# A change to a kernel

A Trainium2 kernel in raw Bass. Each change is traced through the code before it is run; then its result is given, and at the end why.

## The inputs

From the reference program:

~~~python
D_MODEL = 1024
BATCH = 1
SEQ = 256
DEPTH = 1
GRID_W = 64
CTX_LEN = 256
FNET_DIM = 512
FNET_GROUPS = 4
FNET_GROUP_DIM = FNET_DIM // FNET_GROUPS
HG_DIM = 512
HG_HEADS = 4
HG_HEAD_DIM = HG_DIM // HG_HEADS
HG_CHUNK = 16
D_FF = 2816
CONV_K = 3
N_MOD = 6
EPS = 1e-6
OFF_FNET = 0
OFF_Q = OFF_FNET + FNET_DIM
OFF_FF = OFF_Q + HG_DIM
OFF_FB = OFF_FF + HG_DIM
OFF_I = OFF_FB + HG_DIM
OFF_G = OFF_I + HG_DIM
OFF_GA = OFF_G + HG_DIM
OFF_GB = OFF_GA + D_MODEL
IN_DIM = OFF_GB + D_MODEL
CHUNK = 64
N_PREV_CHUNKS = 8
BAND = N_PREV_CHUNKS + 1
D_MIX = D_MODEL
HEAD_DIM = 64
ATTN_WIDTH = D_MIX // 2
N_ATTN_HEADS = ATTN_WIDTH // HEAD_DIM
CONV_WIDTH = D_MIX // 4
POOL_WIDTH = D_MIX - ATTN_WIDTH - CONV_WIDTH
POOL_WINDOWS = (2, 4, 8, 16)
N_POOL_GROUPS = len(POOL_WINDOWS)
POOL_GROUP = POOL_WIDTH // N_POOL_GROUPS
REL_CLIP = 128
D_IN = 3 * ATTN_WIDTH + 3 * CONV_WIDTH + POOL_WIDTH
D_FF_2 = 4 * D_MODEL
NEG_INF = -1e30
_drawn_inputs = setup_inputs
def setup_inputs(seed=0):
    out = dict(first_inputs(seed))
    for name, value in second_inputs(seed + 1).items():
        if name != "x":
            out[name + "_2"] = value
    return out
def setup_inputs(seed=0):
    import zlib
    import numpy as np
    out = dict(_drawn_inputs(seed))
    spreads = {}
    factors = {'ctx': 8.0,
     'c_ctx': 8.0,
     'hg_lb': 8.0,
     'hg_onorm_g': 4.155,
     'ffn_conv_b': 7.899,
     'q_norm_g_2': 8.0,
     'k_norm_g_2': 8.0,
     'rel_bias_2': 6.403}
    for name, (base, spread) in spreads.items():
        noise = np.random.default_rng([zlib.crc32(name.encode()), seed]).standard_normal(out[name].shape)
        drawn = base * np.exp(spread * noise) if base else spread * noise
        out[name] = jnp.asarray(drawn.astype(out[name].dtype))
    for name, factor in factors.items():
        out[name] = (out[name] * factor).astype(out[name].dtype)
    return out
~~~

## The kernel

This version passes the check below. Parts that the changes do not touch are left out, as marked.

~~~python
import numpy as np
import concourse.bass as bass
from concourse import mybir
F32 = mybir.dt.float32
F32R = mybir.dt.float32r
U8 = mybir.dt.uint8
ALU = mybir.AluOpType
ACT = mybir.ActivationFunctionType
AX = mybir.AxisListType
P = 128
T = 256
D = 1024
KT = D // P
# ... lines 14 to 35 left out
def chunk_plan():
# ... lines 37 to 46 left out
    for i in range(22):
        plan.append(("ffn_up", i, 2048))
# ... lines 49 to 58 left out
def weight_tables():
    plan = chunk_plan()
    place = {(name, i): n for n, (name, i, _) in enumerate(plan)}
    split = [(name, i) for name, i, _ in plan if name not in ("ada_p", "ada_hi")]
    turn = {key: q for q, key in enumerate(split)}
    by_pool, by_dve, both = [], [], []
# ... lines 65 to 71 left out
    lo_marks = [[(who, int(at[q])) for who, by, at in (("lo_pool", by_pool, pool_at), ("lo_dve", by_dve, dve_at))
                 if by[q]] for q in range(len(split))]
    return plan, place, split, turn, by_pool, by_dve, both, lo_marks
def product_tables(split):
    ends, groups, claimed, emptied = {}, 0, {}, []
    for name, i in split:
        n = {"w_a": 2, "w_b": 2}.get(name, 1)
        if name == "w_in" and 2 <= i < 8 or (name, i) in (("w_out", 3), ("w_out_2", 3)):
            n = 2
        if (name, i) in (("ffn_down", 10), ("w_mlp2", 15)):
            n = 4
        groups += n
        ends[name, i] = groups
        if name == "w_in":
            e = ([("q_done", i + 1)] if i < 2 else [("f_sig", 2 * i - 3), ("f_sig", 2 * i - 2)] if i < 6 else
                 [("v_done", 2 * i - 11), ("v_done", 2 * i - 10)] if i < 8 else [("fu_done", i - 7)] if i < 10 else
                 [("sg_done", i - 9)] if i < 12 else [("ga_done", i - 11)] if i < 16 else [("gb_done", i - 15)])
        elif name in ("w_a", "w_b"):
            e = [(f"gate_{name[2]}", 2 * i + 1), (f"gate_{name[2]}", 2 * i + 2)]
        elif name in ("w_out", "w_out_2"):
            x = "x1" if name == "w_out" else "x3"
            e = [(x, 2 * i + 2)] if i < 3 else [(x, 7), (x, 8)]
        elif name == "ffn_up":
            e = [("conv", 16 * i + 16)]
        elif name == "w_in_2":
            e = [("proj", i + 1)] if i < 4 else [("val_2", 2 * i - 6)] if i < 6 else [("proj", i - 1)]
        elif name == "w_mlp1":
            e = [("relu", i + 1)]
        else:
            e = []
        claimed[name, i] = len(emptied)
        emptied += e
    return ends, claimed, emptied
MISC = [(f"c{n}", "c_silu", n + 1) for n in range(4)]
MISC += [("ada0", "shift_row", 1), ("colx", "rms_in", 1), ("ada1", "shift_row", 2), ("mod0", "mod", 3),
         ("mod1", "mod", 6), ("ada2", "shift_row", 3), ("ada3", "shift_row", 4), ("mod2", "mod", 9),
         ("mod3", "mod", 12), ("colc", "rms_in", 2), ("rowc", "h1_mul", 16)]
MISC += [(f"ctx_t{n}", "ktt", n + 1) for n in range(4)] + [(f"diag{n}", "diag_out", n + 1) for n in range(2)]
MISC += [(f"lev{n}", "lev_out", n + 1) for n in range(4)] + [(f"state{n}", "st_done", n + 1) for n in range(2)]
MISC += [(f"lev{n}", "lev_out", n + 1) for n in (4, 5)] + [(f"dft1{n}", "t1_done", 2 * n + 2) for n in range(2)]
MISC += [(f"lev{n}", "lev_out", n + 1) for n in range(6, 14)]
MISC += [(f"dft2{n}", "yf_fold", 2 * n + 2) for n in range(2)] + [(f"wide{n}", "wide_out", n + 1) for n in range(2)]
MISC += [(f"out{n}", "on_done", n + 1) for n in range(2)] + [("rdo_col", "rdo_rms", 1)]
MISC += [(f"rdo_row{n}", "rdo_gain", 2 * n + 2) for n in range(2)] + [("col1", "rms_x", 1)]
MISC2 = [("rows2", "rr_done", 2), ("qkc0", "qk_rms", 1), ("qkc1", "qk_rms", 2), ("qkc2", "qk_rms", 3),
         ("kn0", "k_norm", 1), ("qkc3", "qk_rms", 4), ("kn1", "k_norm", 2)]
MISC2 += [(f"sc{n}", "score", (4, 6, 8, 12, 14, 16)[n]) for n in range(6)]
MISC2 += [(f"pt{n}", "pt_done", n + 1) for n in range(6)] + [("pool", "pool_out", 2)]
MISC2 += [(f"av{n}", "mix_lo", n + 3) for n in range(2)] + [("col3", "rms_x", 2), ("rows3", "rr_done", 3)]
def misc_tables():
    where, before = {}, {}
    last = {}
    for n, (name, sem, value) in enumerate(MISC, 1):
        b = 3 + n % 5
        where[name], before[name] = b, last.get(b)
# ... lines 127 to 133 stand in the diff
        where[name], before[name] = b, last[b]
        last[b] = (sem, value)
    return where, before, acc1, [last[b] for b in (4, 5, 6, 7)]
SEMS = """vec_in c_in cctx_in ident_in x_in ctx_in raw0 raw1 raw2 raw3 ada_s0 ada_s1 ada_s2 ada_s3 ada_p0 ada_p1 ada_p2 stores
ones_set c2_silu lb_step lb_exp c_spread c_silu ada_dot ada_col shift_row shift_t mod sq_in sum_x sum_c col_in
rms_in rstd_in row_in h1_mul h1_hi h1_lo w_hi lo_pool lo_dve gemm q_done masks_set f_sig f_gate v_done xs_edge
one_minus scan k_ctx qf ks ctx_t ktt diag diag_out k_merged lev lev_out kf bp state_mm st_done dft1 t1_done
t1_mirror dft2 yf_even yf_fold yf_hi yf_lo wide wide_out o_mm on_done on_sq rdo_col rdo_rms rdo_rstd rdo_row
rdo_gain rdo_norm yh_hi yh_lo fu_done sg_done ga_done gb_done gate_a gate_b merged mg_hi mg_lo side mods x1 sq1
sq1_sum h2_mul h2_hi h2_lo mid conv silu gate a_hi a_lo x2 h3_hi sq2 h3_lo col2 rstd2 rms2 rr_done proj qk_sq qk_col
qk_rms qk_rstd k_row k_norm val_2 score_mm score row_max exp exp_rstd prob pt_mm pt_done x_norm pool_step pool_mm
pool_out conv_2 mix_hi mix_lo av x3 sq3 h4_hi h4_lo sq3_sum relu square f_hi f_lo tables_in late_in col_x rms_x
rstd_x row_x""".split()
def build(nc, io):
    s = {n: nc.alloc_semaphore(n) for n in SEMS}
    plan, place, split, turn, by_pool, by_dve, both, lo_marks = weight_tables()
    ends, claimed, emptied = product_tables(split)
    misc_bank, misc_free, acc1_free, acc2_free = misc_tables()
    starts = {split[q]: (ends[split[q - 1]] if q else 0) for q in range(len(split))}
    start = 16512
    cursor = [start]
    def put(name, shape, dt, offset):
        return nc.alloc_sbuf_tensor_at(name, shape, dt, offset=offset)
    def keep(name, shape, dt=F32):
        size = int(np.prod(shape[1:])) * (1 if dt == U8 else 4)
        t = put(name, shape, dt, cursor[0])
        cursor[0] += (size + 31) // 32 * 32
        return t
    raw = [keep(f"raw{i}", [P, CH]) for i in range(NRAW)]
    whi = [keep(f"whi{i}", [P, CH], F32R) for i in range(NHI)]
    wlo = [keep(f"wlo{i}", [P, CH], F32R) for i in range(NHI)]
    XR = keep("XR", [P, KT, T])
    con = keep("con", [P, NC])
    masks = keep("masks", [P, len(LEVELS), P], U8)
    vec = keep("vec", [P, NV])
    CB = keep("CB", [P, D])
    RC = keep("RC", [P, 64])
    ones = keep("ones", [P, T])
    eps = keep("eps", [P, 1])
    C2 = keep("C2", [P, KT, 2])
    MOD = keep("MOD", [P, 16, 2])
    warmed = keep("warmed", [P, 1])
    A1 = keep("A1", [P, KT, 2])
    MODX = keep("MODX", [P, 32])
    A2 = keep("A2", [P, KT])
    LBE = keep("LBE", [P, 8])
    LBM = keep("LBM", [P, 4])
    LB = keep("LB", [P, 4])
    LB1 = keep("LB1", [P, 4])
    MX = keep("MX", [P, 16])
    SM = keep("SM", [P, 16])
    RR = keep("RR", [P, T])
    RR1 = keep("RR1", [P, T])
    GG = keep("GG", [P, KT])
    G2 = keep("G2", [P, KT, 2])
    base = cursor[0]
    def area(name, shape, kb, dt=F32):
        return put(name, shape, dt, base + int(kb * 1024))
# ... lines 192 to 198 left out
    bank = [nc.alloc_psum_tensor(f"bank{i}", [P, 512], F32) for i in range(8)]
    def product(name, i, j=0):
        return bank[(claimed[name, i] + j + 1) % 3]
# ... lines 202 to 204 left out
        return RC[:, i:i + 1].to_broadcast([P, P])
    def two(ap):
        return ap.rearrange("p (a t) -> p a t", a=2)
    CX = area("CX", [P, KT, T], 32)
    MASKF = area("MASKF", [P, len(LEVELS), P], 40)
    CBX = area("CBX", [P, D], 44)
    def at(t):
        return (start + [*raw, *whi, *wlo].index(t) * CH * 4 - base) / 1024
    ada_buf = {}
    for name, i, kb in (("ada_s", 0, at(whi[1])), ("ada_p", 0, at(wlo[1])), ("ada_s", 1, 64), ("ada_p", 1, 88),
                        ("ada_s", 2, 56), ("ada_p", 2, at(whi[2])), ("ada_s", 3, at(wlo[2]))):
        ada_buf[name, i] = area(f"{name}{i}", [P, CH], kb)
    ada_buf["ada_p", 3] = raw[0]
    CROW = area("CROW", [1, 2 * D], at(wlo[0]))
    MR = area("MR", [2, 4, 2 * P], 96)
    HN = area("HN", [P, 2, KT, T], 72)
    H1h = area("H1h", [P, 2, KT, T], 0, F32R)
    H1l = area("H1l", [P, 2, KT, T], 16, F32R)
    SPARE = [area(f"SPARE{i}", [P, D], 48 + 4 * i) for i in range(2)]
    F = area("F", [P, 2, 2, NH, T], 32)
    K = area("K", [P, 2, 2, NH, T], 48)
    Q = area("Q", [P, NH, T], 96)
    XS = area("XS", [P, 2, NH, T], 72)
    FU = area("FU", [P, NH, T], 76)
    SG = area("SG", [P, NH, T], 88)
    GA = area("GA", [P, 2 * NH, T], 8)
    GB = area("GB", [P, 2 * NH, T], 24)
    QFP = area("QF", [P, 2 * (NH * T + LEVELS[-1])], 40)
    QF = QFP[:, 0:2 * NH * T].rearrange("p (d a t) -> p d a t", d=2, a=NH)
    QB = {h: QFP[:, 0:2 * (NH * T + h)].rearrange("p (two x) -> p two x", two=2) for h in LEVELS}
    KM = area("KM", [P, NH, T], 96)
    A = area("A", [P, 2, NH, T], 56)
    VX = area("VX", [P, 2, NH, P], 68)
    KS = area("KS", [P, NH, T], 72)
    KTT = area("KTT", [P, 2, 2, NH, P], 80)
    VC = area("VC", [P, 2, NH, P], 88)
    ST = area("ST", [P, 2, NH, P], 92)
    T1 = area("T1", [P, 2, NH, T], 80)
    YFh = area("YFh", [P, NH, T], 72, F32R)
    YFl = area("YFl", [P, NH, T], 76, F32R)
    YF = area("YF", [P, NH, T], 64)
    SQo = area("SQo", [P, NH, T], 80)
    RSo = area("RSo", [P, NH, T], 84)
    ON = area("ON", [P, NH, T], 64)
    YHh = area("YHh", [P, NH, T], 48, F32R)
    YHl = area("YHl", [P, NH, T], 52, F32R)
    MGh = area("MGh", [P, KT, T], 0, F32R)
    MGl = area("MGl", [P, KT, T], 16, F32R)
    SQ1 = area("SQ1", [P, KT, T], 48)
    TMP1 = area("TMP1", [P, KT, T], 40)
    H2h = area("H2h", [P, KT, T], 24, F32R)
    H2l = area("H2l", [P, KT, T], 32, F32R)
    BI = area("BI", [P, 8, 384], 72)
    PW = area("PW", [P, 2, P], 96)
    NA = 8
# ... lines 260 to 267 stand in the diff
    PP = area("PP", [P, 20, T], 0)
    SQq = [area(f"SQq{i}", [P, 2, T], 20 + 2 * i) for i in range(2)]
    PT = area("PT", [P, 3, 8, P], 56)
    VV = area("VV", [P, 2, NH, P], 68)
    SCR = area("SCR", [P, 8 * 384], 84)
    SX = [SCR[:, 0:8 * P].rearrange("p (h s) -> p h s", h=8), SCR[:, 8 * P:8 * 384].rearrange("p (h s) -> p h s", h=8)]
    MXh = area("MXh", [P, KT, T], 40, F32R)
    MXl = area("MXl", [P, KT, T], 48, F32R)
    Z = area("Z", [P, 2, T], 72)
    YC = area("YC", [P, 2, T], 74)
    M2 = area("M2", [P, 2, T], 76)
    M4 = area("M4", [P, 2, T], 78)
    M8 = area("M8", [P, T], 80)
    M16 = area("M16", [P, T], 81)
    PM = area("PM", [P, 2, T], 82)
    UP = area("UP", [P, 2, T], 97)
    SQ3 = area("SQ3", [P, KT, T], 72)
    H4h = area("H4h", [P, KT, T], 8, F32R)
    H4l = area("H4l", [P, KT, T], 16, F32R)
    NF = 8
    FH = area("FH", [P, NF, T], 24, F32R)
    FL = area("FL", [P, NF, T], 32, F32R)
    FR = [area(f"FR{i}", [P, 2, T], 88 + 2 * i) for i in range(2)]
    FQ = [area(f"FQ{i}", [P, 2, T], 92 + 2 * i) for i in range(2)]
    dft_l = c("dft_l").rearrange("p (t s n) -> p t s n", t=2, s=2)
    cw = v("conv_w").rearrange("p (f w) -> p f w", w=9)
    cw2 = v("conv_w_2").rearrange("p (f w) -> p f w", w=3)
    lbr = v("hg_lb").rearrange("p (r h) -> p r h", r=2)
    LBE2 = LBE[:, :].rearrange("p (r h) -> p r h", r=2)
    taps = [(dr, dc) for dr in (0, -1, 1) for dc in (0, -1, 1) if (dr, dc) != (0, 0)]
    H = P // 2
    def halves(ap, h):
        return ap.rearrange("p (b two h) -> p b two h", two=2, h=h)
    def weight_free(e, q):
        if q == 0:
            e.wait_ge(s["c_spread"], 4)
        elif q == 1:
            e.wait_ge(s["ada_dot"], 4)
            e.wait_ge(s["ada_col"], 1)
        elif q == 2:
            e.wait_ge(s["ada_col"], 3)
        else:
            e.wait_ge(s["gemm"], ends[split[q - NHI]])
    def low_part(e, q, sem, cols):
        if q == 2:
            e.wait_ge(s["ada_dot"], 16)
        e.wait_ge(s["w_hi"], q + 1)
        step = PIECE if sem == "lo_pool" else cols.stop - cols.start
        for a in range(cols.start, cols.stop, step):
            part = slice(a, a + step)
            m = e.tensor_tensor(wlo[q % NHI][:, part], raw[place[split[q]] % NRAW][:, part],
                                whi[q % NHI][:, part].bitcast(F32), ALU.subtract)
        m.then_inc(s[sem], 1)
    def sync(e):
        def load(n):
            name, i, _ = plan[n]
            if n >= NRAW:
# ... lines 325 to 329 left out
                else:
                    for who, value in lo_marks[turn[gone]]:
# ... lines 332 to 352 left out
        for n in range(8, len(plan)):
            if n == place["ffn_up", 2] + 5:
# ... lines 355 to 362 left out
    def gpsimd(e):
# ... lines 364 to 370 left out
        for m, n in enumerate((4, 2, 1)):
# ... lines 372 to 384 left out
    def scalar(e):
        done = [0]
        def high(upto):
            while done[0] <= min(upto, len(split) - 1):
                q = done[0]
                done[0] += 1
                n = place[split[q]]
                weight_free(e, q)
                e.wait_ge(s[f"raw{n % NRAW}"], 16 * (n // NRAW + 1))
                e.activation(whi[q % NHI][:, :], raw[n % NRAW][:, :], ACT.Copy).then_inc(s["w_hi"], 1)
        def warm(func):
            e.activation(warmed[:, 0:1], eps[:, 0:1], func)
        def root(b, n, width, where, sem):
            e.activation(RC[:, where:where + n], bank[b][:, 0:n], ACT.Sqrt, bias=eps[:, 0:1],
# ... lines 399 to 403 left out
        e.activation(C2[:, :, :], v("c2").rearrange("p (k j) -> p k j", j=2), ACT.Silu).then_inc(s["c2_silu"], 1)
        e.wait_ge(s["lb_step"], 2)
        e.activation(LBE[:, :], LBE[:, :], ACT.Exp).then_inc(s["lb_exp"], 1)
        for n in range(4):
            row = CBX if n // 2 else CB
            e.wait_ge(s["c_spread"], n + 1)
            e.activation(row[:, n % 2 * 512:n % 2 * 512 + 512], bank[misc_bank[f"c{n}"]][:, :],
                         ACT.Silu).then_inc(s["c_silu"], 1)
# ... lines 412 to 415 left out
        def shift_copy(i):
            e.wait_ge(s["ada_col"], i + 1)
            e.activation(MR[:, i, :], bank[misc_bank[f"ada{i}"]][0:2, 0:2 * P], ACT.Copy).then_inc(s["shift_row"], 1)
# ... lines 419 to 428 left out
        high(0)
# ... lines 430 to 432 left out
        high(1)
# ... lines 434 to 436 left out
        high(2)
# ... lines 438 to 442 left out
        def merge_keys(li):
# ... lines 444 to 450 left out
            for d in range(2):
                e.activation(halves(flat(KM[:, :, :]), h)[:, :, d, :], halves(flat(K[:, 0, d, :, :]), h)[:, :, d, :],
                             ACT.Copy).then_inc(s["k_merged"], 1)
        project_evict("w_in", 0, flat(Q[:, 0:2, :]), ACT.Silu, "q_done")
        input_high(1, range(0, 4))
        project_evict("w_in", 1, flat(Q[:, 2:4, :]), ACT.Silu, "q_done")
        input_high(1, range(4, 8))
        high(3)
        for i in range(2, 20):
            high(i + 2)
# ... lines 461 to 470 left out
            elif i < 8:
                two_ = slice(2 * (i - 6), 2 * (i - 6) + 2)
                for j, dst in enumerate((VC, VX)):
                    e.wait_ge(s["gemm"], starts["w_in", i] + j + 1)
                    e.activation(dst[:, :, two_, :],
                                 product("w_in", i, j)[:, :].rearrange("p (t f c) -> p t f c", t=2, f=2),
                                 ACT.Copy).then_inc(s["v_done"], 1)
            elif i < 10:
                e.wait_ge(s["k_ctx"], 2)
                project_evict("w_in", i, flat(FU[:, 2 * (i - 8):2 * (i - 8) + 2, :]), ACT.Copy, "fu_done")
            elif i < 12:
                e.wait_ge(s["state_mm"], 2)
                project_evict("w_in", i, flat(SG[:, 2 * (i - 10):2 * (i - 10) + 2, :]), ACT.Silu, "sg_done")
# ... lines 484 to 487 left out
            if i == 6:
                for n in range(4):
                    e.wait_ge(s["ctx_t"], n + 1)
                    e.activation(flat(KTT[:, n // 2, n % 2, :, :]), bank[misc_bank[f"ctx_t{n}"]][:, :],
                                 ACT.Copy).then_inc(s["ktt"], 1)
                for t in range(2):
                    e.wait_ge(s["diag"], t + 1)
                    e.activation(A[:, t, :, t * P:(t + 1) * P],
                                 bank[misc_bank[f"diag{t}"]][:, :].rearrange("p (h t) -> p h t", h=NH),
                                 ACT.Copy).then_inc(s["diag_out"], 1)
                merge_keys(0)
            if i == 9:
                for d in range(2):
                    e.wait_ge(s["state_mm"], d + 1)
                    e.activation(flat(ST[:, d, :, :]), bank[misc_bank[f"state{d}"]][:, :],
                                 ACT.Copy).then_inc(s["st_done"], 1)
            if i == 10:
                for t in range(2):
                    src = bank[misc_bank[f"dft1{t}"]][:, :].rearrange("p (g n) -> p g n", g=NH)
                    e.wait_ge(s["dft1"], t + 1)
                    e.activation(T1[:, t, :, 0:H + 1], src[:, :, 0:H + 1], ACT.Copy).then_inc(s["t1_done"], 1)
                    e.activation(T1[:, t, :, P + 1:P + H], src[:, :, H + 1:P], ACT.Copy).then_inc(s["t1_done"], 1)
            if 7 <= i < 13:
                merge_keys(i - 6)
            if i == 14:
                for gp in range(2):
                    y = YF[:, 2 * gp:2 * gp + 2, :]
                    e.wait_ge(s["dft2"], gp + 1)
                    e.activation(y[:, :, 0:P + 1], two(bank[misc_bank[f"dft2{gp}"]][:, :])[:, :, 0:P + 1],
                                 ACT.Copy).then_inc(s["yf_even"], 1)
                    e.wait_ge(s["yf_fold"], 2 * gp + 2)
                    e.activation(YFh[:, 2 * gp:2 * gp + 2, :], y, ACT.Copy).then_inc(s["yf_hi"], 1)
                for d in range(2):
                    ts = slice(P, T) if d == 0 else slice(0, P)
                    e.wait_ge(s["wide"], d + 1)
                    e.activation(A[:, d, :, ts], bank[misc_bank[f"wide{d}"]][:, :].rearrange("p (h t) -> p h t", h=NH),
                                 ACT.Copy).then_inc(s["wide_out"], 1)
            if i == 15:
                e.wait_ge(s["yf_lo"], 2)
                for hp in range(2):
                    e.wait_ge(s["o_mm"], hp + 1)
                    e.activation(flat(ON[:, 2 * hp:2 * hp + 2, :]), bank[misc_bank[f"out{hp}"]][:, :],
                                 ACT.Copy).then_inc(s["on_done"], 1)
                    e.wait_ge(s["on_done"], hp + 1)
                    e.activation(SQo[:, 2 * hp:2 * hp + 2, :], ON[:, 2 * hp:2 * hp + 2, :],
                                 ACT.Square).then_inc(s["on_sq"], 1)
            if i == 16:
                e.wait_ge(s["rdo_col"], 1)
                root(misc_bank["rdo_col"], 8, P, 8, "rdo_rms")
            if i == 17:
                for hp in range(2):
                    e.wait_ge(s["rdo_norm"], hp + 1)
                    e.activation(YHh[:, 2 * hp:2 * hp + 2, :], ON[:, 2 * hp:2 * hp + 2, :],
                                 ACT.Copy).then_inc(s["yh_hi"], 1)
        high(turn["w_b", 1])
        for i in range(2):
            high(turn["w_b", i] + 2)
            for n in (2 * i, 2 * i + 1):
                e.wait_ge(s["merged"], n + 1)
                e.activation(MGh[:, 2 * n:2 * n + 2, :], GA[:, 2 * n:2 * n + 2, :], ACT.Copy).then_inc(s["mg_hi"], 1)
        warm(ACT.Sqrt)
        for i in range(4):
            high(turn["w_out", i] + 2)
            for f, n in ([(2 * i, 2)] if i < 3 else [(6, 1), (7, 1)]):
                e.wait_ge(s["x1"], f + n)
                e.activation(SQ1[:, f:f + n, :], XR[:, f:f + n, :], ACT.Square).then_inc(s["sq1"], 1)
        e.wait_ge(s["col_x"], 1)
        root(misc_bank["col1"], 2, D, 0, "rms_x")
        warm(ACT.Silu)
        for k in range(KT):
            e.wait_ge(s["h2_mul"], k + 1)
            e.activation(H2h[:, k, :], TMP1[:, k, :], ACT.Identity, bias=MODX[:, 8 + k:9 + k]).then_inc(s["h2_hi"], 1)
        def gated_high(i):
# ... lines 561 to 567 stand in the diff
                b = product("ffn_up", i)
                e.wait_ge(s["gemm"], ends["ffn_up", i])
                if i >= 4:
                    e.wait_ge(s["gate"], i - 3)
                for j in range(2):
                    f = i + 22 * j
                    e.activation(Y[i % 4][:, j, :], b[:, j * T:(j + 1) * T], ACT.Identity, bias=v("conv_b", f, 1),
                                 scale=cw[:, f, 4:5]).then_inc(s["mid"], 1)
                high(turn["ffn_up", i] + 3)
            if i >= 2:
# ... lines 578 to 584 stand in the diff
                high(turn["ffn_down", (i - 5) // 2] + 2)
        high(turn["ffn_down", 10] + 2)
        e.wait_ge(s["mods"], 4)
        for i in range(4):
            e.wait_ge(s["x2"], 2 * i + 2)
            for k in (2 * i, 2 * i + 1):
                e.activation(H3h[:, k, :], XR[:, k, :], ACT.Identity, scale=GG[:, k:k + 1]).then_inc(s["h3_hi"], 1)
            e.activation(SQ2[:, 2 * i:2 * i + 2, :], XR[:, 2 * i:2 * i + 2, :], ACT.Square).then_inc(s["sq2"], 1)
        def qk_squares(i):
            e.wait_ge(s["proj"], i + 1)
            if i >= 2:
                e.wait_ge(s["qk_col"], i - 1)
            e.activation(SQq[i % 2][:, :, :], PP[:, 2 * i:2 * i + 2, :], ACT.Square).then_inc(s["qk_sq"], 1)
        def qk_root(i):
            e.wait_ge(s["qk_col"], i + 1)
            root(misc_bank[f"qkc{i}"], 8, 64, 16 + 8 * i, "qk_rms")
        high(turn["w_in_2", 0] + 2)
        e.wait_ge(s["rstd2"], 3)
        e.activation(RC[:, 0:4], RC[:, 0:4], ACT.Sqrt).then_inc(s["rms2"], 1)
        high(turn["w_in_2", 1] + 2)
        e.wait_ge(s["row_x"], 2)
        b = bank[misc_bank["rows2"]]
        e.activation(RR1[:, :], b[:, T:2 * T], ACT.Copy).then_inc(s["rr_done"], 1)
        e.activation(RR[:, :], b[:, 0:T], ACT.Copy).then_inc(s["rr_done"], 1)
        qk_squares(0)
        qk_squares(1)
        qk_root(0)
        high(turn["w_in_2", 2] + 2)
        qk_squares(2)
        qk_root(1)
        high(turn["w_in_2", 3] + 2)
        qk_squares(3)
        qk_root(2)
        high(turn["w_in_2", 4] + 2)
        qk_root(3)
        high(turn["w_in_2", 6] + 2)
        def exponents(g):
            for t in range(2):
                e.wait_ge(s["row_max"], 2 * g + 2)
                for n in range(4 * g, 4 * g + 4):
                    at_ = 8 * g + 4 * t + n % 4
                    e.activation(SX[t][:, n, :], SX[t][:, n, :], ACT.Exp, bias=MX[:, 8 * t + n:8 * t + n + 1],
                                 accum_out=SM[:, at_:at_ + 1]).then_inc(s["exp"], 1)
        def turn_probabilities(g):
            for n in range(3):
                e.wait_ge(s["pt_mm"], 3 * g + n + 1)
                e.activation(PT[:, n, 4 * g:4 * g + 4, :].rearrange("p a b -> p (a b)"),
                             bank[misc_bank[f"pt{3 * g + n}"]][:, :], ACT.Copy).then_inc(s["pt_done"], 1)
        exponents(0)
        high(turn["w_in_2", 7] + 2)
        exponents(1)
        high(turn["w_in_2", 8] + 2)
        turn_probabilities(0)
        high(turn["w_in_2", 9] + 2)
        turn_probabilities(1)
        e.wait_ge(s["pool_out"], 2)
        e.activation(MXh[:, 6:8, :], UP[:, :, :], ACT.Copy).then_inc(s["mix_hi"], 1)
        e.wait_ge(s["conv_2"], 8)
        e.activation(MXh[:, 4:6, :], YC[:, :, :], ACT.Copy).then_inc(s["mix_hi"], 1)
        for tp in range(2):
            e.wait_ge(s["av"], tp + 1)
            e.activation(MXh[:, 2 * tp:2 * tp + 2, :], two(bank[misc_bank[f"av{tp}"]][:, :]),
                         ACT.Copy).then_inc(s["mix_hi"], 1)
        warm(ACT.Sqrt)
        for i in range(4):
            high(turn["w_out_2", i] + 2)
# ... lines 651 to 656 left out
        high(turn["w_mlp1", 0] + 2)
# ... lines 658 to 660 left out
        e.activation(RR[:, :], bank[misc_bank["rows3"]][:, 0:T], ACT.Copy).then_inc(s["rr_done"], 1)
        for i in range(18):
            if i < 16:
                high(turn["w_mlp1", i] + 2)
# ... lines 665 to 670 left out
                e.activation(FH[:, at_:at_ + 2, :], FQ[i % 2][:, :, :], ACT.Copy).then_inc(s["f_hi"], 1)
            if i >= 2:
                high(turn["w_mlp2", i - 2] + 2)
    def vector(e):
# ... lines 675 to 681 left out
        def reciprocal(n, where, wait, sem):
            e.wait_ge(s[wait[0]], wait[1])
            e.reciprocal(RC[:, where:where + n], RC[:, where:where + n]).then_inc(s[sem], 1)
# ... lines 685 to 711 left out
        def scales(t, j):
            n = t.stop - t.start
            where = slice(8 + t.start, 8 + t.stop)
            e.tensor_tensor(MOD[:, where, j], MOD[:, where, j], v("ada_b", where.start, n).unsqueeze(2),
# ... lines 716 to 718 left out
            e.scalar_tensor_tensor(A1[:, t, j], MOD[:, where, j], 1.0, v("norm1_g", t.start, n).unsqueeze(2),
# ... lines 720 to 722 left out
        def modulation(i):
# ... lines 724 to 726 left out
            e.tensor_tensor(MOD[:, 2 * i:2 * i + 2, :],
                            bank[misc_bank[f"mod{i}"]][:, 0:4].rearrange("p (f j) -> p f j", j=2),
# ... lines 729 to 759 left out
        for m, n in enumerate((4, 2, 1)):
# ... lines 761 to 769 left out
        input_tiles(0, XR, bank[0], [0, 1])
        modulation(1)
        input_tiles(0, XR, bank[0], [2, 3])
# ... lines 773 to 776 left out
        input_tiles(0, XR, bank[0], [4, 5])
# ... lines 778 to 780 left out
        input_tiles(0, XR, bank[0], [6, 7])
# ... lines 782 to 786 left out
        input_tiles(1, CX, bank[misc_bank["rowc"]], range(0, 4))
        input_tiles(1, CX, bank[misc_bank["rowc"]], range(4, 8))
# ... lines 789 to 791 left out
        def decay():
            for n, (x, d) in enumerate(((1, 0), (1, 1), (0, 0), (0, 1))):
# ... lines 794 to 835 left out
        def level(li):
            for t in range(2):
# ... lines 838 to 842 left out
                e.copy_predicated(A[:, t, :, t * P:(t + 1) * P], masks[:, li, :].unsqueeze(1).to_broadcast([P, NH, P]),
                                  bank[misc_bank[f"lev{2 * li + t}"]][:, :].rearrange("p (h t) -> p h t", h=NH)
# ... lines 845 to 847 left out
        for i in range(2, 20):
# ... lines 849 to 873 left out
            if i == 14:
                for gp in range(2):
                    y = YF[:, 2 * gp:2 * gp + 2, :]
                    sin = two(bank[misc_bank[f"dft2{gp}"]][:, :])[:, :, P + 1:T]
# ... lines 878 to 887 left out
            if i == 17:
                e.wait_ge(s["sg_done"], 2)
                e.wait_ge(s["on_sq"], 2)
                for hp in range(2):
                    e.wait_ge(s["rdo_row"], hp + 1)
                    for j in range(2):
                        h = 2 * hp + j
                        e.scalar_tensor_tensor(RSo[:, h, :], bank[misc_bank[f"rdo_row{hp}"]][:, j * T:(j + 1) * T],
# ... lines 896 to 902 left out
                                    YHh[:, 2 * hp:2 * hp + 2, :].bitcast(F32), ALU.subtract).then_inc(s["yh_lo"], 1)
        e.wait_ge(s["ga_done"], 4)
        for n in range(4):
            e.wait_ge(s["gemm"], starts["w_a", 0] + n + 1)
            e.tensor_tensor(flat(GA[:, 2 * n:2 * n + 2, :]), product("w_a", n // 2, n % 2)[:, :], flat(GA[:, 2 * n:2 * n + 2, :]),
                            ALU.mult).then_inc(s["gate_a"], 1)
        e.wait_ge(s["gb_done"], 4)
        for n in range(4):
            f = slice(2 * n, 2 * n + 2)
            e.wait_ge(s["gemm"], starts["w_b", 0] + n + 1)
            e.tensor_tensor(flat(GB[:, f, :]), product("w_b", n // 2, n % 2)[:, :], flat(GB[:, f, :]), ALU.mult).then_inc(s["gate_b"], 1)
            e.wait_ge(s["gate_b"], n + 1)
            e.wait_ge(s["gate_a"], n + 1)
            e.tensor_tensor(GA[:, f, :], GA[:, f, :], GB[:, f, :], ALU.add).then_inc(s["merged"], 1)
            e.wait_ge(s["mg_hi"], n + 1)
            e.tensor_tensor(MGl[:, f, :], GA[:, f, :], MGh[:, f, :].bitcast(F32), ALU.subtract).then_inc(s["mg_lo"], 1)
        e.wait_ge(s["side"], 32)
        e.tensor_tensor(MODX[:, :], MODX[:, :], v("ada_b", 16, 32), ALU.add).then_inc(s["mods"], 1)
        e.wait_ge(s["mods"], 1)
        e.tensor_copy(G2[:, :, 0], ones[:, 0:KT]).then_inc(s["mods"], 1)
        e.tensor_tensor(G2[:, :, 1], v("final_g"), v("final_g"), ALU.mult).then_inc(s["mods"], 1)
        e.tensor_tensor(GG[:, :], v("final_g"), v("norm1_g_2"), ALU.mult).then_inc(s["mods"], 1)
        e.scalar_tensor_tensor(A2[:, :], MODX[:, 16:24], 1.0, v("norm2_g"), ALU.add, ALU.mult).then_inc(s["mods"], 1)
        def add_to_x(src, f, gate, sem):
            for k in f:
                e.scalar_tensor_tensor(XR[:, k, :], src[:, k % 2 * T:k % 2 * T + T],
                                       1.0 if gate is None else MODX[:, gate + k:gate + k + 1], XR[:, k, :],
                                       ALU.mult, ALU.add).then_inc(s[sem], 1)
        def project(name, gate, x, sq, sq_sem, sum_sem, lower):
            for i in range(3):
                e.wait_ge(s["gemm"], starts[name, i] + 1)
                add_to_x(product(name, i), (2 * i, 2 * i + 1), gate, x)
                lower((2 * i, 2 * i + 1))
                if i:
                    e.wait_ge(s[sq_sem], i + 1)
                    if i == 2:
                        e.wait_ge(s[sum_sem], 1)
                    e.tensor_tensor(sq[:, 0:2, :], sq[:, 0:2, :], sq[:, 2 * i:2 * i + 2, :],
                                    ALU.add).then_inc(s[sum_sem], 1)
            for j in range(2):
                e.wait_ge(s["gemm"], starts[name, 3] + j + 1)
                add_to_x(product(name, 3, j), (6 + j,), gate, x)
                lower((6 + j,))
        project("w_out", 0, "x1", SQ1, "sq1", "sq1_sum", lambda ks: None)
        reciprocal(2, 0, ("rms_x", 1), "rstd_x")
        e.wait_ge(s["row_x"], 1)
        e.wait_ge(s["mods"], 5)
        e.wait_ge(s["x1"], 8)
        def h2_low(k):
            e.wait_ge(s["h2_hi"], k + 1)
            e.scalar_tensor_tensor(H2l[:, k, :], TMP1[:, k, :], MODX[:, 8 + k:9 + k], H2h[:, k, :].bitcast(F32),
                                   ALU.add, ALU.subtract).then_inc(s["h2_lo"], 1)
        for k in range(KT):
            e.scalar_tensor_tensor(TMP1[:, k, :], XR[:, k, :], A2[:, k:k + 1], bank[misc_bank["row1"]][:, 0:T],
                                   ALU.mult, ALU.mult).then_inc(s["h2_mul"], 1)
            if k:
                h2_low(k - 1)
        h2_low(KT - 1)
        def convolve(i):
            y = Y[i % 4]
            b = product("ffn_up", i)
            n = 16 * i
            e.wait_ge(s["mid"], 2 * i + 2)
            for m, (dr, dc) in enumerate(taps):
                for j in range(2):
                    f = i + 22 * j
                    z = b[:, j * T:(j + 1) * T].rearrange("p (r c) -> p r c", c=64)
                    o = y[:, j, :].rearrange("p (r c) -> p r c", c=64)
                    r0, r1, c0, c1 = max(0, -dr), min(4, 4 - dr), max(0, -dc), min(64, 64 - dc)
                    tap = 3 * (dr + 1) + dc + 1
                    if m:
                        e.wait_ge(s["conv"], n + 2 * m - 1 + j)
                    e.scalar_tensor_tensor(o[:, r0:r1, c0:c1], z[:, r0 + dr:r1 + dr, c0 + dc:c1 + dc],
                                           cw[:, f, tap:tap + 1], o[:, r0:r1, c0:c1], ALU.mult,
                                           ALU.add).then_inc(s["conv"], 1)
# ... lines 978 to 989 stand in the diff
                gated(i - 2)
            if i < 22:
                convolve(i)
            if i >= 2:
                gated_low(i - 2)
        def h3_low(i):
            for k in (2 * i, 2 * i + 1):
                e.wait_ge(s["h3_hi"], k + 1)
                e.scalar_tensor_tensor(H3l[:, k, :], XR[:, k, :], GG[:, k:k + 1], H3h[:, k, :].bitcast(F32),
                                       ALU.mult, ALU.subtract).then_inc(s["h3_lo"], 1)
        low(turn["w_in_2", 0])
        for i in range(4):
            e.wait_ge(s["gemm"], starts["ffn_down", 10] + i + 1)
            add_to_x(bank[4 + i], (2 * i, 2 * i + 1), 24, "x2")
            if i:
                h3_low(i - 1)
        h3_low(3)
        b = bank[misc_bank["col2"]]
        e.wait_ge(s["col2"], 4)
        e.tensor_scalar(RC[:, 0:2], b[:, 0:4:2], 1.0 / D, EPS, ALU.mult, ALU.add).then_inc(s["rstd2"], 1)
        e.tensor_scalar(RC[:, 2:4], b[:, 1:4:2], 1.0 / D, None, ALU.mult).then_inc(s["rstd2"], 1)
        e.wait_ge(s["rstd2"], 2)
        e.scalar_tensor_tensor(RC[:, 2:4], RC[:, 0:2], EPS, RC[:, 2:4], ALU.mult, ALU.add).then_inc(s["rstd2"], 1)
        reciprocal(4, 0, ("rms2", 1), "rstd2")
        def project_in(i):
            e.wait_ge(s["gemm"], starts["w_in_2", i] + 1)
            if i == 0:
                e.wait_ge(s["rr_done"], 2)
            e.tensor_tensor(PP[:, 2 * i:2 * i + 2, :], two(product("w_in_2", i)[:, :]),
                            RR[:, :].unsqueeze(1).to_broadcast([P, 2, T]), ALU.mult).then_inc(s["proj"], 1)
        def values_2(i):
            two_ = slice(2 * (i - 4), 2 * (i - 4) + 2)
            e.wait_ge(s["gemm"], starts["w_in_2", i] + 1)
            for t in range(2):
                e.tensor_scalar(VV[:, t, two_, :],
                                product("w_in_2", i)[:, t * T:(t + 1) * T].rearrange("p (f c) -> p f c", f=2),
                                RC[:, 2 + t:3 + t], None, ALU.mult).then_inc(s["val_2"], 1)
        def qk_rstd(i):
            reciprocal(8, 16 + 8 * i, ("qk_rms", i + 1), "qk_rstd")
        def k_norm(i):
            x = flat(PP[:, 2 * i:2 * i + 2, :])
            e.wait_ge(s["k_row"], i - 1)
            e.wait_ge(s["qk_sq"], i + 1)
            e.scalar_tensor_tensor(x, x, v("k_g"), bank[misc_bank[f"kn{i - 2}"]][:, :], ALU.mult,
                                   ALU.mult).then_inc(s["k_norm"], 1)
        bi = BI[:, :, :].rearrange("p a b -> p (a b)")
        def scores(g):
            if g == 0:
                e.wait_ge(s["late_in"], 32)
            for m, (t, n0, per) in enumerate(((0, 4 * g, 4), (1, 4 * g, 2), (1, 4 * g + 2, 2))):
                ns = P * (t + 1)
                b = bank[misc_bank[f"sc{3 * g + m}"]]
                e.wait_ge(s["score_mm"], 3 * g + m + 1)
                for n in range(per):
                    h = HORDER[n0 + n]
                    col = 16 + 8 * (h // 4) + 2 * (2 * (h // 2 % 2) + t) + h % 2
                    off = 8 * P * t + (n0 + n) * ns
                    e.scalar_tensor_tensor(SX[t][:, n0 + n, :], b[:, n * ns:(n + 1) * ns], RC[:, col:col + 1],
                                           bi[:, off:off + ns], ALU.mult, ALU.add).then_inc(s["score"], 1)
            e.wait_ge(s["score"], 8 * g + 8)
            for t in range(2):
                e.tensor_reduce(MX[:, 8 * t + 4 * g:8 * t + 4 * g + 4], SX[t][:, 4 * g:4 * g + 4, :], AX.X, ALU.max,
                                negate=True).then_inc(s["row_max"], 1)
# ... lines 1053 to 1060 left out
        def pooling():
# ... lines 1062 to 1072 left out
            for n, (f, src, w) in enumerate(((0, M2[0:64, 0, :], 2), (0, M4[64:128, 0, :], 4), (1, M8[0:64, :], 8),
# ... lines 1074 to 1125 left out
        for f in range(2):
            e.tensor_scalar(UP[:, f, :], bank[misc_bank["pool"]][:, f * T:(f + 1) * T], v("pool_scale", f, 1), None,
# ... lines 1128 to 1133 left out
        for tp in range(2):
            mix_low(two(bank[misc_bank[f"av{tp}"]][:, :]), 2 * tp, 3 + tp)
# ... lines 1136 to 1143 left out
        for i in range(18):
            if i < 16:
                low(turn["w_mlp1", i] + 2)
# ... lines 1147 to 1163 left out
            if i >= 2:
                low(turn["w_mlp2", i - 2] + 2)
        for i in range(4):
            e.wait_ge(s["gemm"], starts["w_mlp2", 15] + i + 1)
            add_to_x(bank[4 + i], (2 * i, 2 * i + 1), None, "x3")
    def tensor(e):
        def weights(name, i):
            q = turn[name, i]
# ... lines 1172 to 1182 left out
        def misc(name):
            if misc_free[name]:
                e.wait_ge(s[misc_free[name][0]], misc_free[name][1])
            return bank[misc_bank[name]]
# ... lines 1187 to 1190 left out
        def rows(b, cols, sem):
            for i, col in enumerate(cols):
                m = e.matmul(b[:, i * P:(i + 1) * P], col, ident, start=True, stop=True)
            m.then_inc(s[sem], 1)
        def by_tokens(b, h, l, xh, xl, ready=None):
            part = lambda w, k: w[:, :].rearrange("p (f k c) -> p f k c", f=2, k=KT)[:, :, k, :]
            for k in range(KT):
                if ready is not None:
                    ready(k)
                for t in range(2):
                    out = b[:, t * T:(t + 1) * T].rearrange("p (f c) -> p f c", f=2)
                    th, tl = xh[:, k, t * P:(t + 1) * P], xl[:, k, t * P:(t + 1) * P]
                    for n, (x, w) in enumerate(((th, part(h, k)), (tl, part(h, k)), (th, part(l, k)))):
# ... lines 1204 to 1206 left out
        def transposes(name, sem, srcs):
            b = misc(name)
            for n, src in enumerate(srcs):
# ... lines 1210 to 1255 left out
        rows(bank[0], [wide(0), wide(1)], "row_in")
# ... lines 1257 to 1287 left out
        def pair(name, i, xh, xl, ks=range(KT), ready=None, apart=False, midway=None):
            h, l = weights(name, i)
            bs = [group(name, i), group(name, i, 1)] if apart else [group(name, i)] * 2
            todo = [(n, k, j) for j in range(2) for n, k in enumerate(ks)] if apart else [
                (n, k, j) for n, k in enumerate(ks) for j in range(2)]
# ... lines 1293 to 1302 left out
        for i in range(2, 20):
# ... lines 1304 to 1314 left out
            elif i < 8:
                h, l = weights("w_in", i)
                for j, x in enumerate((1, 0)):
# ... lines 1318 to 1448 left out
        def contract(name, j, xh, xl, slots, hi_sem, lo_sem, per, last):
# ... lines 1450 to 1454 left out
            for m_, (n, f) in enumerate(todo):
# ... lines 1456 to 1459 left out
                m = mm3(bank[4 + f // 2][:, f % 2 * T:(f % 2 + 1) * T], h, l, (n * KT + f) * P, xh[:, k % slots, :],
# ... lines 1461 to 1465 left out
        for i in range(24):
            if i < 22:
                pair("ffn_up", i, H2h, H2l, ready=h2_ready if i == 0 else None)
            if i >= 5 and i % 2:
                contract("ffn_down", (i - 5) // 2, AH, AL, NA, "a_hi", "a_lo", 1, 21)
        contract("ffn_down", 10, AH, AL, NA, "a_hi", "a_lo", 1, 21)
        def residual_columns(b, i):
# ... lines 1473 to 1477 left out
            m.then_inc(s["col2"], 1)
# ... lines 1479 to 1481 left out
        b2 = bank[misc_bank["col2"]]
        def midway_0():
            misc("col2")
# ... lines 1485 to 1508 left out
        def scores(g):
            for m_, (t, n0, per) in enumerate(((0, 4 * g, 4), (1, 4 * g, 2), (1, 4 * g + 2, 2))):
# ... lines 1511 to 1518 left out
        def turn_probabilities(g):
            for n, (t, c0) in enumerate(((0, 0), (1, 0), (1, P))):
# ... lines 1521 to 1622 left out
def constants():
# ... lines 1624 to 1634 left out
    both = np.stack([np.cos(ang) * s, -np.sin(ang) * s])
# ... lines 1636 to 1644 left out
    for n, h in enumerate(LEVELS):
        masks[:, n] = (i[:, None] // (2 * h) == i[None, :] // (2 * h)) & (i[:, None] // h != i[None, :] // h)
    return con, masks
def bias_rows(rel):
    t, s = np.arange(T)[:, None], np.arange(T)[None, :]
    full = rel[:, np.clip(t - s, -128, 128) + 128]
    full = np.where((s // 64 <= t // 64)[None], full, np.float32(-1e30)).astype(rel.dtype)
# ... lines 1652 to 1655 left out
def kernel(**inputs):
# ... lines 1657 to 1676 left out
    arrays = {
# ... lines 1678 to 1688 left out
        "ffn_up": tiles(g["ffn_up"][0], 2, [f for i in range(22) for f in (i, i + 22)]),
# ... lines 1690 to 1703 left out
~~~

## The check

Each version is built for the chip and then run in the instruction-level simulator with its race detector on. The run must end, and the outputs must be finite and agree with the reference within bounds. A version can fail by a data race, a semaphore race, a deadlock, NaN or inf, wrong values, a read of memory that it has not written, or a refusal by the build. The simulator fills memory that was never written with NaN and refuses most reads of bytes that still belong to an earlier tile. The race detector takes semaphore waits and drains, with what follows from them, as order. Queue order serves between TensorE's matmuls and transposes, except in the row-tile case below; on another engine it does not order a compute instruction's write after an earlier compute instruction's read, whatever the distance. It also counts as data races, when nothing orders them, two engines on one PSUM bank and 32-partition quadrant, reads included; two matmuls from different row tiles of one tiling mode into one bank and quadrant; and two Pool instructions in which different Q7 cores both read or both write the same 16 partitions, the cores being counted from each operand's start partition. A wait on an engine's compute instruction covers its earlier compute instructions. Most reads of SBUF or PSUM bytes last written under another tensor's name are refused, padding included.

## Change 1, to the kernel above

~~~diff
--- before.py
+++ after.py
@@ -127,7 +127,7 @@
         last[b] = (sem, value)
     where["row1"], before["row1"] = 3, last[3]
     acc1 = [last[b] for b in (4, 5, 6, 7)]
-    where["col2"], before["col2"] = 3, ("h2_mul", 8)
+    where["col2"], before["col2"] = 3, ("a_lo", 22)
     last = {3: ("rstd2", 2), **{4 + i: ("x2", 2 * i + 2) for i in range(4)}}
     for n, (name, sem, value) in enumerate(MISC2, 1):
         b = 3 + n % 5
@@ -260,8 +260,7 @@
     AH = area("AH", [P, NA, T], 0, F32R)
     AL = area("AL", [P, NA, T], 8, F32R)
     Y = [area(f"Y{i}", [P, 2, T], (56, 58, 64, 66)[i]) for i in range(4)]
-    SI = [area(f"SI{i}", [P, T], 60 + i) for i in range(2)]
-    AT = [area(f"AT{i}", [P, T], 62 + i) for i in range(2)]
+    SI, AT = bank[3][:, 0:T], bank[3][:, T:2 * T]
     SQ2 = area("SQ2", [P, KT, T], 48)
     H3h = area("H3h", [P, KT, T], 24, F32R)
     H3l = area("H3l", [P, KT, T], 32, F32R)
@@ -561,7 +560,7 @@
             e.wait_ge(s["gate"], i + 1)
             if i >= NA:
                 e.wait_ge(s["gemm"], ends["ffn_down", (i - NA) // 2])
-            e.activation(AH[:, i % NA, :], AT[i % 2][:, :], ACT.Copy).then_inc(s["a_hi"], 1)
+            e.activation(AH[:, i % NA, :], AT, ACT.Copy).then_inc(s["a_hi"], 1)
         for i in range(24):
             if i < 22:
                 high(turn["ffn_up", i] + 2)
@@ -578,7 +577,9 @@
                 gated_high(i - 2)
             if 1 <= i < 23:
                 e.wait_ge(s["conv"], 16 * (i - 1) + 15)
-                e.activation(SI[(i - 1) % 2][:, :], Y[(i - 1) % 4][:, 0, :], ACT.Silu).then_inc(s["silu"], 1)
+                if i == 1:
+                    e.wait_ge(s["h2_mul"], 8)
+                e.activation(SI, Y[(i - 1) % 4][:, 0, :], ACT.Silu).then_inc(s["silu"], 1)
             if i == 22:
                 warm(ACT.Sqrt)
             if i >= 5 and i % 2:
@@ -978,12 +979,12 @@
         def gated(i):
             e.wait_ge(s["silu"], i + 1)
             e.wait_ge(s["conv"], 16 * i + 16)
-            if i >= 2:
-                e.wait_ge(s["a_lo"], i - 1)
-            e.tensor_tensor(AT[i % 2][:, :], SI[i % 2][:, :], Y[i % 4][:, 1, :], ALU.mult).then_inc(s["gate"], 1)
+            if i:
+                e.wait_ge(s["a_lo"], i)
+            e.tensor_tensor(AT, SI, Y[i % 4][:, 1, :], ALU.mult).then_inc(s["gate"], 1)
         def gated_low(i):
             e.wait_ge(s["a_hi"], i + 1)
-            e.tensor_tensor(AL[:, i % NA, :], AT[i % 2][:, :], AH[:, i % NA, :].bitcast(F32),
+            e.tensor_tensor(AL[:, i % NA, :], AT, AH[:, i % NA, :].bitcast(F32),
                             ALU.subtract).then_inc(s["a_lo"], 1)
         for i in range(24):
             if i >= 2:
~~~

### Trace

1. The diff, hunk by hunk.
   - Hunk 1: the bank-3 entry "col2" now waits for ("a_lo", 22) instead of ("h2_mul", 8).
   - Hunk 2: SI and AT, each a pair of [P, T] SBUF areas at 60 to 63 KiB, become single views: SI is bank[3] columns 0 to 255 and AT is bank[3] columns 256 to 511, both F32.
   - Hunk 3: `gated_high` on ScalarE reads the single AT.
   - Hunk 4: the Silu on ScalarE writes the single SI, after an added wait on h2_mul 8 at i == 1.
   - Hunk 5: `gated` on VectorE waits a_lo i (for i ≥ 1) instead of a_lo i-1 (for i ≥ 2), reads SI and writes AT; `gated_low` reads AT.

2. Hunk 1. Does TensorE reach bank 3 while SI or AT is alive? "row1" and "col2" both sit in bank 3. `misc("col2")` waits for a_lo 22, which is raised by `gated_low(21)`, the last AT read. That read waits for a_hi 22, raised by the last ScalarE read of AT. The last SI write, SI(21), is issued at i = 22 and read by `gated(21)`, which precedes `gated_low(21)`. All bank-3 use of the loop therefore lies before a_lo 22. A hang from this wait is not suggested either: the printed `contract("ffn_down", 10, ...)` stands before `midway_0` on the tensor queue and is passed a_lo too, and nothing on VectorE before a_lo 22 takes col2.

3. Other users of banks. `product` picks index modulo 3, so banks 0 to 2; the contraction of ffn_down uses bank[4 + f // 2], so banks 4 to 7. Bank 3 is left to row1, the new views, and then col2.

4. Entry into bank 3. row1 is read by VectorE in the eight TMP1 products that raise h2_mul. ScalarE waits for h2_mul 8 before its first Silu, and its H2h loop already waited for it at k = 7. The first SI write is therefore after the last read of row1, and that read itself follows the row_x wait on the matmul.

5. Operand rules. SI and AT are fp32, 1 KiB each, together exactly the 2 KiB bank. The Silu writes 4-byte elements to PSUM, which ScalarE may do. `gated` takes SI from PSUM and Y from SBUF; `gated_low` takes AT from PSUM and AH from SBUF. That is one PSUM tensor input each, the most the Trainium skill's PSUM page allows a VectorE instruction. All are legal.

6. Byte hazards of the single buffers.
   - SI(i-1) over SI(i-2): at ScalarE trip i, `gated_high(i-2)` waits for gate i-1, raised by `gated(i-2)`, the reader of SI(i-2). The overwrite follows that read.
   - AT(i) over AT(i-1): `gated(i)` waits for a_lo i, raised by `gated_low(i-1)`, and that one had waited for a_hi i, raised by the ScalarE reader. Both readers are covered.
   - First trip: `gated(0)` waits for silu 1, so SI has been written before it is read, and `gated_high(0)` waits for gate 1 before reading AT.
   By bytes alone, nothing is left open.

7. Bank hazards. SI and AT share bank 3 on all four quadrants, and two engines use it. The skill's PSUM page says that different addresses in one bank and quadrant still collide, so every ScalarE access to bank 3 has to be ordered against every VectorE access to it, whichever half each touches. The accesses are: SI(n) write (ScalarE), `gated(n)` (VectorE), `gated_high(n)` (ScalarE), `gated_low(n)` (VectorE).

8. Trip i = 2 by hand. ScalarE: mid up to 6 for Y[2]; `gated_high(0)` waits for gate 1, reads AT, raises a_hi to 1; then it waits for conv 16·1 + 15 = 31 and writes SI(1), raising silu to 2.
   VectorE: `gated(0)` waits for silu 1 and conv 16, writes AT, raises gate to 1; `convolve(2)` waits for mid 6 and then issues its 16 taps; `gated_low(0)` waits for a_hi 1, reads AT in bank 3, raises a_lo to 1.

9. Is the SI(1) write ordered after `gated_low(0)`? Its waits are gate 1 and conv 31. conv 31 comes from `convolve(1)`, in VectorE trip 1, before `gated(0)`. Gate 1 comes from `gated(0)`, also earlier than `gated_low(0)`. No ScalarE line on that path waits for a_lo; the only printed a_lo waits are in `gated` on VectorE and the new one for col2 on TensorE. So this direction has no order.

10. Is `gated_low(0)` ordered after the SI(1) write? Its own wait is a_hi 1, raised just before SI(1) is written. Earlier on VectorE, `convolve(2)` waits for mid 6, also raised earlier on ScalarE. The wait for silu 2 belongs to `gated(1)`, in VectorE trip 3, after `gated_low(0)`. This direction has no order either.

11. A middle trip, i = 10: SI(9) is written after gate 9 and conv 159, while `gated_low(8)` needs a_hi 9 and follows `convolve(10)`. silu 10 is first waited for by `gated(9)` in trip 11. The same pair is open. At i = 22, SI(21) against `gated_low(20)` is open in the same way, with `convolve(22)` absent, so the two can follow a_hi 21 almost together.

12. The lines elided within the ScalarE and VectorE loops are few; those shown by the diff and the text around it are contiguous for the pair in question: `gated_high(i - 2)`, the conv wait, the i == 1 wait, then the Silu. No hidden wait can stand between them.

13. The other pairs close: `gated(i-2)` against `gated_high(i-2)` by gate, and `gated_high(i-2)` against `gated_low(i-2)` by a_hi. `gated(i-1)` against SI(i-1) closes by silu, and `gated_low(i-1)` against `gated(i)` by a_lo.

14. Weighing. Lifetimes, operands, deadlock and values hold. One pair is open from trip 2 to trip 22: a ScalarE write to columns 0 to 255 of bank 3 and a VectorE read of columns 256 to 511 of the same bank and quadrants, with no chain of waits either way. In separate SBUF slots the same pair shared no memory. The race detector counts two engines on one PSUM bank and quadrant as a data race, so the forecast is that the run will be stopped by it at SI(1) against `gated_low(0)`.

Verdict before the run: it fails with a data race (chance of passing: 4 in 100).

### Result

The version failed with a data race.

~~~text
PsumBankConflict: PSUM bank conflict (core 0): DVE READ(bank3) and the earlier Activation WRITE(bank3) both use PSUM bank 3, partitions 0-31, and nothing orders them: the earlier instruction is Activation instruction #162 and engine DVE is only synchronized with Activation instructions through #161.
Prior Instruction I-801 : ACT Activation wait:S[conv]>=31 out=[dt.float32@bank3_set:[[512, 128], [1, 256]]] in=[dt.float32@Y1_136_set:[[512, 128], [1, 256]], 0, 1, 0] func=ActivationFunctionType.Silu  update:S[silu]++1
Current Instruction I-1953 : DVE TensorTensor wait:S[a_hi]>=1 out=[dt.float32r@AL_134_set:[[2048, 128], [1, 256]]] in=[dt.float32@bank3_set+256:[[512, 128], [1, 256]], dt.float32@AH_133_set:[[2048, 128], [1, 256]]] op=AluOpType.subtract  update:S[a_lo]++1
~~~

## Trying a fix

Steps 9 and 10 found this fault: the message's Activation write, waiting for conv 31, is SI(1), and the DVE subtract, waiting for a_hi 1, is `gated_low(0)`. The repair must make the Silu of trip i wait for a_lo i - 1, from trip 2.

~~~diff
--- before.py
+++ after.py
@@ -580,4 +580,6 @@
                 if i == 1:
                     e.wait_ge(s["h2_mul"], 8)
+                if i >= 2:
+                    e.wait_ge(s["a_lo"], i - 1)
                 e.activation(SI, Y[(i - 1) % 4][:, 0, :], ACT.Silu).then_inc(s["silu"], 1)
             if i == 22:
~~~

The wait puts `gated_low(i - 2)` before SI(i - 1) in trips 2 to 22; gate, a_hi and silu order the other bank-3 pairs. The new risk is a deadlock, but `gated_low(i - 2)` needs silu i - 1, mid 2i + 2 and a_hi i - 1 at most, all raised before this wait on ScalarE. At exit, a_lo 22 still protects col2. A pass is likely; a fault hidden behind the first remains the main doubt. Chance of passing: 91 in 100.

The patched version passed the check.

The run confirms that the `a_lo` wait cures the conflict for the simulator; the patched version was not run on a chip. It gives up the overlap of the Silu with `convolve(i)` and `gated_low(i - 2)`. The forecast's "at most" is short: `gated(i - 2)` also waits for `conv` and `a_lo`, both raised earlier by VectorE itself, and in trip 22, where `convolve(22)` is absent, no `mid` past 44 is needed. The "must" before the patch is too strong: by the printed lines, a wait in `gated_low(i)` for `silu` i + 2, for i up to 20, would order the same pair the other way, though that was not run.

## Why change 1 failed

The deciding rule is that two engines on one PSUM bank and quadrant need an order even where they touch different columns. It comes from the check's description and the Trainium skill's PSUM page. Before the change, separate SBUF areas protected these lines, since the unordered pair shared no memory. That page measured a ScalarE write against a VectorE read raising `PSUM_COLLISION`, so on a chip the unordered pair can raise that error, and the read can return wrong data, when the two overlap.

The trace in hindsight. Steps 7, 9 and 10 decided it: the shared bank, then the two missing orders. The numbers for trips 10 and 22 recount: `conv` 159, `a_hi` 9 and `a_hi` 21. Step 2 rested partly on the order of calls in left-out tensor lines. Step 12 need not have allowed for elided lines, because the listing and the diff together print both loops whole. The failing run stopped at the first conflict, so the pairs from trip 3 on were not run to a report; the code left them open in the same way. The patched version's wait covers them too, from trip 2 to trip 22, and since each `gated(i)` after the first waits for a Silu that itself waited for `a_lo` i, the wait on `a_lo` in `gated` is now implied by the one on `silu`.

To carry over. When SBUF scratch shared by two engines moves into one PSUM bank, check that every access by one engine to that bank and quadrant is ordered with every access by the other. Waits that protected separate buffers, or only the same bytes, may not be enough.
